# A change to a kernel

A Trainium2 kernel in raw Bass. Each change is traced through the code before it is run; then its result is given, and at the end why.

## The inputs

From the reference program:

~~~python
D_MODEL = 1024
BATCH = 1
SEQ = 512
DEPTH = 2
HEAD_DIM = 64
H_A = D_MODEL // HEAD_DIM
KV_A = 4
G_A = H_A // KV_A
WINDOW_A = 128
BLOCK_A = 128
H_B = D_MODEL // HEAD_DIM
DILATED_GROUPS = ((128, 1), (512, 4), (2048, 16))
N_GROUPS_B = len(DILATED_GROUPS)
BLOCK_B = 64
D_FF = -(-8 * D_MODEL // (3 * 256)) * 256
RMS_EPS = 1e-6
NEG = -1e30
DEPTH_2 = 1
CTX_LEN = 256
GRID_W = 64
H_M = 8
D_HM = 64
W_M = H_M * D_HM
H_R = 8
D_HR = 64
W_R = H_R * D_HR
MIX_W = W_M + W_R
W_LORA = 64
A_LORA = 64
G_LORA = 128
CONV_K = 3
CONV_CH = 2 * W_M + 3 * W_R
SECTION_WIDTHS = (W_M, W_M, W_R, W_R, W_R, W_M, W_M, 4 * H_M, W_LORA, W_LORA, A_LORA, G_LORA)
IN_COLS = sum(SECTION_WIDTHS)
SPLIT_POINTS = tuple(int(v) for v in np.cumsum(SECTION_WIDTHS)[:-1])
CHUNK = 64
N_GROUPS = 4
E_PER_GROUP = 8
N_EXPERTS = N_GROUPS * E_PER_GROUP
TOP_K_IN_GROUP = 2
D_EXPERT = 512
MOE_BLOCK = 256
ALPHA = (2.0 * DEPTH_2) ** 0.25
BETA = (8.0 * DEPTH_2) ** -0.25
DECAY_SCALE = math.exp(-0.5)
def setup_inputs(seed=0):
    out = dict(first_inputs(seed))
    for name, value in second_inputs(seed + 1).items():
        if name != "x":
            out[name + "_2"] = value
    return out
def setup_inputs(seed=0):
    import zlib
    import numpy as np
    out = dict(_drawn_inputs(seed))
    spreads = {}
    factors = {'norm_mix': 3.337,
     'sink_a': 21.344,
     'ctx_2': 3.955,
     'c_ctx_2': 3.542,
     'm_bias_i_2': 14.157,
     'm_bias_f_2': 2.698,
     'm_norm_w_2': 4.641,
     'r_kk_2': 138.409,
     'r_ka_2': 3.158,
     'r_norm_w_2': 4.119,
     'r_norm_b_2': 19.394,
     'ln2_b_2': 2.823,
     'rt_g_b_2': 19.681,
     'rt_e_b_2': 14.563}
    for name, (base, spread) in spreads.items():
        noise = np.random.default_rng([zlib.crc32(name.encode()), seed]).standard_normal(out[name].shape)
        drawn = base * np.exp(spread * noise) if base else spread * noise
        out[name] = jnp.asarray(drawn.astype(out[name].dtype))
    for name, factor in factors.items():
        out[name] = (out[name] * factor).astype(out[name].dtype)
    return out
~~~

## The kernel

This version passes the check below. Parts that the changes do not touch are left out, as marked.

~~~python
from contextlib import ExitStack
import numpy as np
import concourse.bass as bass
from concourse import mybir
F32 = mybir.dt.float32
F32R = mybir.dt.float32r
U32 = mybir.dt.uint32
FLAG = mybir.dt.bfloat16
ALU = mybir.AluOpType
ACT = mybir.ActivationFunctionType
AX = mybir.AxisListType
P = 128
D = 1024
DC = D // P
T = 512
TT = T // P
DH = 64
HEADS = 16
D_FF = -(-8 * D // (3 * 256)) * 256
FC = D_FF // P
BLOCKS = 16
UNIT = BLOCKS * P
RING = 4
EPS = 1e-6
FAR = 1e33
U_QKV_A = 12 * DC // BLOCKS
U_OUT = DC * DC // BLOCKS
U_GATE_UP = FC
# ... lines 29 to 35 stand in the diff
        self.hi_ready, self.lo_ready = hi_ready, lo_ready
        self.at, self.split, self.whole_units = 0, 0, 0
    def arrived(self, pe, j, i):
        n = self.at + i
        pe.wait_ge(self.loaded[n % RING], 16 * (j + (n // RING + 1)))
        return self.ring[n % RING]
    def write_hi(self, act, j, i):
        n = self.at + i
        act.wait_ge(self.loaded[n % RING], 16 * (j + (n // RING + 1)))
        if n >= 2:
            act.wait_ge(self.used, j * RING + (n - 1))
        act.copy(self.hi[n % 2][:, :], self.ring[n % RING][:, :]).then_inc(self.hi_ready, 1)
    def write_hi_by(self, dve, i):
        n = self.at + i
        dve.wait_ge(self.loaded[n % RING], 16 * (n // RING + 1))
        dve.wait_ge(self.used, n - 1)
        dve.tensor_copy(self.hi[n % 2][:, :], self.ring[n % RING][:, :]).then_inc(self.hi_ready, 1)
    def write_lo(self, pool, j, i):
        n = self.at + i
        pool.wait_ge(self.hi_ready, j * RING + (self.split_at(n) + 1))
        pool.tensor_tensor(self.lo[n % RING][:, :], self.ring[n % RING][:, :],
                           self.hi[n % 2][:, :].bitcast(F32), ALU.subtract).then_inc(self.lo_ready, 1)
    def split_at(self, n):
        return n - self.whole_units
    def end(self, units, ahead=0):
        self.at += units
        self.split = ahead
    def parts(self, pe, j, i):
        n = self.at + i
        pe.wait_ge(self.lo_ready, j * RING + (self.split_at(n) + 1))
        return self.hi[n % 2], self.lo[n % RING]
    def halves(self, i):
        n = self.at + i
        return self.hi[n % 2], self.lo[n % RING]
    def load(self, sp, n):
        sp.dma_start(self.ring[n % RING][:, :], self.stream[n]).then_inc(self.loaded[n % RING], 16)
    def feed(self, sp, units, ahead=RING, first=0, rounds=0, between=None):
        def one(j, i):
            n = self.at + i
            sp.wait_ge(self.used, j * RING + (n + 1))
            sp.dma_start(self.ring[n % RING][:, :], self.stream[j * RING + (n + RING)]).then_inc(
                self.loaded[n % RING], 16)
# ... lines 78 to 91 left out
def over(eng, count, step, body, least=2):
    whole = count // step if count // step >= least else 0
    if whole:
        with eng.Fori(0, whole) as j:
# ... lines 96 to 103 left out
class Core:
    def __init__(self, nc):
        self.nc, self.retired = nc, []
    def semaphores(self, name, names):
        fresh = [self.nc.alloc_semaphore(f"{name}_{n}") for n in names]
        if self.retired:
            self.nc.clear_and_free_semaphores(self.retired)
        self.retired = fresh
        return fresh
class Normed:
    NAMES = ("h_hi_ready", "h_lo_ready", "summed", "mean_ready", "root_ready", "rstd_ready", "turned", "columns_ready")
    def __init__(self, ctx, nc, c, x, h, gain, name, columns=0, fresh=False):
        self.c, self.x, self.h, self.gain, self.columns, self.fresh = c, x, h, gain, columns, fresh
        self.squares = ctx.enter_context(nc.sbuf_tensor(f"{name}_squares", [P, 2, T], F32)) if fresh else None
    def names(self):
        return self.NAMES + (Squares.NAMES if self.fresh else ())
    def use(self, semaphores):
        n = len(self.NAMES)
        (self.h_hi_ready, self.h_lo_ready, self.summed, self.mean_ready, self.root_ready, self.rstd_ready, self.turned,
         self.columns_ready) = semaphores[:n]
        if self.fresh:
            self.sq = Squares(self.c, self.x, self.squares, semaphores[n:n + 2])
        return semaphores[len(self.names()):]
    def gain_of(self, k):
        return self.c.cols[:, self.gain + k:self.gain + k + 1]
    def scalar(self, act, k):
        if self.fresh:
# ... lines 131 to 135 left out
    def vector(self, dve, between=None):
        c = self.c
        for k in range(DC):
            dve.wait_ge(self.h_hi_ready, k + 1)
            dve.scalar_tensor_tensor(out=self.h[1][:, k, :], in0=self.x[:, k, :], scalar=self.gain_of(k), in1=self.h[0][:, k, :].bitcast(F32),
                                     op0=ALU.mult, op1=ALU.subtract).then_inc(self.h_lo_ready, 1)
            if k == 6 and not self.fresh:
                self.mean(dve)
        if self.fresh:
            between(dve)
            for k in range(DC):
                self.sq.add(dve, k)
            self.mean(dve)
        dve.wait_ge(self.root_ready, 1)
        dve.reciprocal(c.rstd[:, :], c.rstd[:, :]).then_inc(self.rstd_ready, 1)
        dve.wait_ge(self.rstd_ready, 1)
        if self.columns and not self.fresh:
            self.take_columns(dve)
# ... lines 154 to 162 left out
    def tensor(self, pe):
        if self.fresh:
# ... lines 165 to 173 left out
class Squares:
    NAMES = ("squared", "added_up")
# ... lines 176 to 190 left out
def ffn_stage(nc, c, w, h, x, gain, name, next_gain=None, ahead=1, rows=()):
    with ExitStack() as ctx:
        def sb(n, shape, dt=F32):
            return ctx.enter_context(nc.sbuf_tensor(f"{name}_{n}", shape, dt))
        hidden = sb("hidden_hi", [P, FC, T], F32R), sb("hidden_lo", [P, FC, T], F32R)
        silu, whole = sb("silu", [P, 2, T]), sb("whole", [P, 2, T])
        normed, squares_of = Normed(ctx, nc, c, x, h, gain, name), sb("squares", [P, 2, T])
# ... lines 198 to 202 left out
        gate_done, silu_ready, whole_ready, hidden_hi_ready, hidden_ready, down_done, added = normed.use(rest)
        bank = c.bank
        units = U_GATE_UP + U_DOWN
        with nc.Block() as block:
# ... lines 207 to 218 left out
            def _(pool):
                over(pool, units - w.split + ahead, RING, lambda j, i: w.write_lo(pool, j, w.split + i))
            @block.tensor
            def _(pe):
                def gate_up(first, j, i):
                    unit = w.parts(pe, j, first + i)
                    if first + i >= 2:
                        pe.wait_ge(whole_ready, j * RING + (first + i - 1))
                    for half in range(2):
                        for k in range(DC):
# ... lines 229 to 231 left out
                            m = product(pe, bank[2 * (i % 2) + half][:, :], [part[:, b:b + P] for part in unit],
# ... lines 233 to 239 left out
                for m_ in range(DC):
                    if m_ >= 2:
                        pe.wait_ge(added, m_ - 1)
                    for k in range(FC):
                        b = m_ * FC + k
                        if b % BLOCKS == 0:
                            unit = w.parts(pe, 0, FC + b // BLOCKS)
# ... lines 247 to 249 left out
                        m = product(pe, bank[4 + m_ % 2][:, :], [part[:, q:q + P] for part in unit],
# ... lines 251 to 253 left out
                        elif k == FC - 1:
# ... lines 255 to 261 left out
            def _(act):
                for k in range(DC):
                    normed.scalar(act, k)
                w.write_hi(act, 0, 1)
                normed.root(act)
                def one(j, i):
                    act.wait_ge(gated, j * RING + (i + 1))
                    act.activation(silu[:, i % 2, :], silu[:, i % 2, :], ACT.Silu).then_inc(silu_ready, 1)
                    w.write_hi(act, j, i + 2)
                    act.wait_ge(whole_ready, j * RING + (i + 1))
                    act.copy(hidden[0][:, j * RING + i, :], whole[:, i % 2, :]).then_inc(hidden_hi_ready, 1)
                over(act, FC, RING, one)
                at = FC + 2
                for m_ in range(DC):
                    until = min(units + ahead, FC + (FC * (m_ + 1) - 1) // BLOCKS + 2)
                    for n in range(at, until):
                        w.write_hi(act, 0, n)
# ... lines 279 to 282 left out
            def _(dve):
                normed.vector(dve)
                def one(j, i):
# ... lines 286 to 293 left out
                    dve.tensor_tensor(hidden[1][:, j * RING + i, :], whole[:, i % 2, :], hidden[0][:, j * RING + i, :].bitcast(F32),
                                      ALU.subtract).then_inc(hidden_ready, 1)
# ... lines 296 to 315 left out
class ContextNorm:
    NAMES = ("ctx_summed", "ctx_mean_ready", "ctx_centered", "ctx_squared", "ctx_square_summed", "ctx_var_ready", "ctx_root_ready",
             "ctx_rstd_ready", "ctx_scaled", "ctx_placed", "ctx_hi_ready", "ctx_lo_ready", "ctx_stored")
    def __init__(self, c, src, parts, rows, scale, shift, kept):
        self.c, self.src, self.parts, self.rows, self.scale, self.shift, self.kept = c, src, parts, rows, scale, shift, kept
        self.squares = parts[1][:, :, :].bitcast(F32)
    def use(self, semaphores):
        (self.summed, self.mean_ready, self.centered, self.squared, self.square_summed, self.var_ready, self.root_ready, self.rstd_ready,
         self.scaled, self.placed, self.hi_ready, self.lo_ready, self.stored) = semaphores
    def store(self, sp):
        sp.wait_ge(self.hi_ready, DC)
        sp.dma_start(self.kept[0], self.parts[0][:, :, :].bitcast(F32)).then_inc(self.stored, 16)
        sp.wait_ge(self.lo_ready, DC)
# ... lines 329 to 338 left out
    def center(self, dve):
# ... lines 340 to 342 left out
        for k in range(DC):
            dve.tensor_tensor(self.src[:, k, :], self.src[:, k, :], self.rows[:, 0, :], ALU.subtract).then_inc(self.centered, 1)
# ... lines 345 to 353 left out
    def low(self, dve):
        for k in range(DC):
            dve.wait_ge(self.hi_ready, k + 1)
            dve.tensor_tensor(self.parts[1][:, k, :], self.src[:, k, :], self.parts[0][:, k, :].bitcast(F32), ALU.subtract).then_inc(self.lo_ready, 1)
# ... lines 358 to 364 left out
    def place(self, act):
        for k in range(DC):
            act.wait_ge(self.scaled, k + 1)
            act.activation(self.src[:, k, :], self.src[:, k, :], ACT.Identity, bias=self.shift(k), scale=self.scale(k)).then_inc(self.placed, 1)
            if k >= 1:
                self.high(act, k - 1)
        self.high(act, DC - 1)
    def high(self, act, k):
        act.wait_ge(self.placed, k + 1)
        act.copy(self.parts[0][:, k, :], self.src[:, k, :]).then_inc(self.hi_ready, 1)
def out_stage(nc, c, w, o, parts, x, name, kept=None, context=None):
    BANKS = 7 if context else 8
    with ExitStack() as ctx:
        chunk_done, added, o_hi_ready, o_ready, x_back, squared, added_up, *more = c.semaphores(
            name, ("chunk_done", "added", "o_hi_ready", "o_ready", "x_back", "squared", "added_up") + (ContextNorm.NAMES if context else ()))
        sq = Squares(c, x, ctx.enter_context(nc.sbuf_tensor(f"{name}_squares", [P, 2, T], F32)), (squared, added_up))
        bank = c.bank
        if context:
            context.use(more)
        with nc.Block() as block:
# ... lines 385 to 397 left out
            def _(pool):
                for n in range(w.split, U_OUT):
                    w.write_lo(pool, 0, n)
            @block.scalar
            def _(act):
                for k in range(DC):
                    act.copy(parts[0][:, k, :], o[:, k, :]).then_inc(o_hi_ready, 1)
                w.write_hi(act, 0, 1)
                if context:
                    context.square(act)
                w.write_hi(act, 0, 2)
                w.write_hi(act, 0, 3)
                for m_ in range(DC):
# ... lines 411 to 414 left out
                    if m_ == 6:
                        w.write_hi(act, 0, U_OUT)
# ... lines 417 to 419 left out
            def _(pe):
                for m_ in range(DC):
                    if m_ % 2 == 0:
                        unit = w.parts(pe, 0, m_ // 2)
                    if m_ >= BANKS:
                        pe.wait_ge(added, m_ - BANKS + 1)
                    for k in range(DC):
# ... lines 427 to 429 left out
                        m = product(pe, bank[m_ % BANKS][:, :], [part[:, b:b + P] for part in unit], [part[:, k, :] for part in parts],
                                    k == 0, k == DC - 1)
                    m.then_inc((chunk_done, w.used)[m_ % 2], 1)
# ... lines 433 to 437 left out
            def _(dve):
                for k in range(DC):
                    dve.wait_ge(o_hi_ready, k + 1)
                    dve.tensor_tensor(parts[1][:, k, :], o[:, k, :], parts[0][:, k, :].bitcast(F32), ALU.subtract).then_inc(o_ready, 1)
                if context:
                    context.center(dve)
                if kept is not None:
                    dve.wait_ge(x_back, 16)
                for m_ in range(DC):
                    if m_ % 2 == 0:
                        dve.wait_ge(chunk_done, m_ // 2 + 1)
                    else:
                        dve.wait_ge(w.used, w.at + m_ // 2 + 1)
                    dve.tensor_tensor(x[:, m_, :], x[:, m_, :], bank[m_ % BANKS][:, :], ALU.add).then_inc(added, 1)
                    if m_ >= 1:
                        sq.add(dve, m_ - 1)
                    if m_ == 6:
                        dve.wait_ge(w.lo_ready, w.split_at(w.at + U_OUT))
                        w.write_lo(dve, 0, U_OUT)
                    if context and m_ == 3:
                        context.scale_rows(dve)
                    if context and m_ == 4:
                        context.low(dve)
                sq.add(dve, DC - 1)
    w.end(U_OUT, 1)
def project_a_stage(nc, c, w, h, x, x_of, ident, gain, q, k_, v, scale, constants):
    KVC = 2
    bank = c.bank
# ... lines 466 to 473 stand in the diff
                for k in range(DC):
                    sp.dma_start(x[:, k, :], x_of[:, k, :]).then_inc(c.x_loaded[k], 16)
                w.load(sp, 1)
                sp.dma_start(c.ident[:, :], ident).then_inc(c.ident_loaded, 16)
                for n in range(2, RING):
                    w.load(sp, n)
                sp.dma_start(scale[0], scale[1]).then_inc(scale_loaded, 16)
                for to, of in constants:
                    sp.dma_start(to, of).then_inc(constants_loaded, 16)
                w.feed(sp, U_QKV_A)
# ... lines 484 to 489 stand in the diff
            def _(pe):
# ... lines 491 to 497 stand in the diff
                    if m_ == 5:
                        pe.wait_ge(c.ident_loaded, 16)
                        normed.turn(pe)
                    if m_ >= 4:
                        pe.wait_ge(copied, m_ - 3)
                    for k in range(DC):
                        if m_ == 0:
                            pe.wait_ge(normed.h_lo_ready, k + 1)
                        b = (m_ % 2 * DC + k) * P
                        m = product(pe, bank[m_ % 4][:, :], [part[:, b:b + P] for part in unit], [part[:, k, :] for part in h],
                                    k == 0, k == DC - 1)
                    m.then_inc((chunk_done, w.used)[m_ % 2], 1)
                unit = w.parts(pe, 0, U_QKV_A - 1)
                pe.wait_ge(normed.columns_ready, 1)
                for t in range(TT):
                    for k in range(DC):
                        m = product(pe, bank[4 + t][:, 0:2 * P], [part[:, k, t * P:(t + 1) * P] for part in h],
                                    [part[:, 2 * k * P:2 * (k + 1) * P] for part in unit], k == 0, k == DC - 1)
# ... lines 516 to 524 stand in the diff
                    normed.sq.square(act, k)
                normed.root(act)
                for n in range(2, U_QKV_A):
# ... lines 528 to 534 stand in the diff
                    if m_ == 4:
                        normed.take_columns(dve)
                    if m_ % 2 == 0:
                        dve.wait_ge(chunk_done, m_ // 2 + 1)
                    else:
                        dve.wait_ge(w.used, w.at + m_ // 2 + 1)
                    if m_ < DC:
                        dve.scalar_tensor_tensor(out=q[:, m_, :], in0=bank[m_ % 4][:, :], scalar=scale[0][:, m_:m_ + 1], in1=c.rstd[:, :],
                                                 op0=ALU.mult, op1=ALU.mult).then_inc(copied, 1)
                    else:
                        dve.tensor_tensor(k_[:, m_ - DC, :], bank[m_ % 4][:, :], c.rstd[:, :], ALU.mult).then_inc(copied, 1)
                for t in range(TT):
                    if t < TT - 1:
                        dve.wait_ge(v_done, t + 1)
                    else:
                        dve.wait_ge(w.used, w.at + U_QKV_A)
                    dve.tensor_scalar(v[:, t, :], bank[4 + t][:, 0:2 * P], c.rstd_columns[:, 0, t:t + 1], None, ALU.mult).then_inc(v_copied, 1)
    w.end(U_QKV_A)
ADA_TILES = 4
ADA_WIDE = P // ADA_TILES
class Modulation:
    NAMES = ("cleared", "spread_ready", "pick_ready", "rows_turned", "strips_added", "mod_ready", "mod1_ready")
    def __init__(self, ctx, nc, c, w, cond, bias, mod, mod1):
        def sb(n, shape):
            return ctx.enter_context(nc.sbuf_tensor(f"ada_{n}", shape, F32))
        self.c, self.w, self.cond, self.bias, self.mod, self.mod1 = c, w, cond, bias, mod, mod1
        self.n_out = 6 * DC
        self.groups = U_ADA // 2
        self.spread, self.pick, self.rows = sb("spread", [P, DC, ADA_WIDE]), sb("pick", [P, ADA_WIDE]), sb("rows", [P, self.n_out * P])
    def use(self, semaphores):
        self.cleared, self.spread_ready, self.pick_ready, self.rows_turned, self.strips_added, self.mod_ready, self.mod1_ready = semaphores
# ... lines 566 to 570 left out
    def tensor(self, pe, n):
# ... lines 572 to 575 left out
        unit = self.w.arrived(pe, 0, n)
        for q in range(ADA_TILES):
            m = pe.matmul(self.c.bank[7][q * ADA_WIDE:(q + 1) * ADA_WIDE, :], self.spread[:, n % 2 * ADA_TILES + q, :], unit[:, q * T:(q + 1) * T],
# ... lines 579 to 603 left out
def attention_stage(nc, c, w, items, name, sink, project=None, modulation=None):
# ... lines 605 to 610 left out
    with ExitStack() as ctx:
        def sb(n, shape):
            return ctx.enter_context(nc.sbuf_tensor(f"{name}_{n}", shape, F32))
# ... lines 614 to 621 left out
        if modulation:
            modulation.use(more)
# ... lines 624 to 636 left out
        def PT_parts(i, half):
            at, parts = 0, []
            for place in PT(i, half):
                wide = min(place.shape[-1], items[i].keys - at)
                parts.append((place, at, wide))
                at += wide
            return parts
# ... lines 644 to 652 left out
        with nc.Block() as block:
# ... lines 654 to 661 left out
            if project:
                @block.gpsimd
                def _(pool):
                    for n in range(w.split, project.units):
                        w.write_lo(pool, 0, n)
            @block.tensor
            def _(pe):
                def pair_chunk(pair, j, ks=range(DC)):
                    n = pair * per + j
                    if ks[0] == 0:
# ... lines 672 to 674 left out
                        w.parts(pe, 0, n // 2)
                    unit = w.halves(n // 2)
                    for k in ks:
                        b = (n % 2 * DC + k) * P
                        m = product(pe, project.bank_of(pair, j), [part[:, b:b + P] for part in unit],
# ... lines 680 to 694 left out
                def values(i):
# ... lines 696 to 699 left out
                    for n, parts in enumerate(it.values):
                        for half, (value, t, first, last) in enumerate(parts):
# ... lines 702 to 706 left out
                for i in range(N + LAG + 1):
                    chunks = chunks_after(i)
                    if i < N:
# ... lines 710 to 712 left out
                        for n, parts in enumerate(it.scores):
                            if project and i % in_pair == 0:
                                pe.wait_ge(pair_chunk_copied, i // in_pair * per + 2 * n + 2)
                            for half, to, lhs, rhs, at in parts:
# ... lines 717 to 736 left out
            def _(dve):
# ... lines 738 to 757 left out
                for i in range(N + LAG + 1):
                    if i < N:
# ... lines 760 to 768 left out
                        if sink is not None:
                            at = it.heads[0]
                            dve.tensor_tensor(sunk[:, i, :], sink[:, at:it.heads[1] + 1:it.heads[1] - at], top[:, i, :],
                                              ALU.subtract).then_inc(sink_shifted, 1)
# ... lines 773 to 785 left out
                    if i == N + 1:
                        if project:
                            dve.wait_ge(w.lo_ready, w.split_at(w.at + project.units))
# ... lines 789 to 796 left out
            def _(act):
# ... lines 798 to 805 left out
                for i in range(N + LAG):
# ... lines 807 to 818 left out
                    if i >= LAG:
                        if i - LAG >= 1:
                            act.wait_ge(out_done, i - LAG)
                        for half in HALVES:
                            act.wait_ge(turned, 2 * (i - LAG) + half + 1)
                            for place, at, wide in PT_parts(i - LAG, half):
                                copied = act.copy(probT[:, half, at:at + wide], place[:, 0:wide])
                            copied.then_inc(probT_ready, 1)
# ... lines 827 to 869 left out
class ProjectB:
# ... lines 871 to 875 left out
    def copy(self, eng, w, pair, j, done, copied):
        n = pair * self.chunks + j
        if n % 2 == 0:
            eng.wait_ge(done, n // 2 + 1)
        else:
            eng.wait_ge(w.used, w.at + n // 2 + 1)
        src, dst, rstd = self.bank_of(pair, j), self.qk[pair % 2][:, j, :], self.c.rstd[:, :]
        if j != 1:
            src, rstd = (v.rearrange("p (i r) -> p r i", r=4) for v in (src, rstd))
            dst = dst.rearrange("p (r i) -> p r i", r=4)
        if j % 2 == 0:
            eng.scalar_tensor_tensor(out=dst, in0=src, scalar=self.scale[:, pair:pair + 1], in1=rstd, op0=ALU.mult, op1=ALU.mult).then_inc(copied, 1)
        else:
            eng.tensor_tensor(dst, src, rstd, ALU.mult).then_inc(copied, 1)
def values_b_stage(nc, c, w, h, x, gain, v, dist, constants):
    with ExitStack() as ctx:
        normed = Normed(ctx, nc, c, x, h, gain, "v_b", columns=2)
        whole_dist = ctx.enter_context(nc.sbuf_tensor("whole_dist", [P, TT, WIDE_B], F32))
        copied_act, copied_dve, dist_loaded, dist_ready, constants_loaded = normed.use(c.semaphores(
# ... lines 895 to 897 left out
        with nc.Block() as block:
            @block.sync
            def _(sp):
                sp.dma_start(whole_dist[:, :, :], dist[1]).then_inc(dist_loaded, 16)
                for to, of in constants:
                    sp.dma_start(to, of).then_inc(constants_loaded, 16)
                w.feed(sp, U_V_B)
                sp.wait_ge(constants_loaded, 16 * len(constants))
# ... lines 906 to 910 left out
            def _(pe):
                normed.tensor(pe)
                for n in range(6):
# ... lines 914 to 920 left out
                    for k in range(DC):
                        if k % 4 == 0:
                            unit = w.parts(pe, 0, 2 * n + k // 4)
# ... lines 924 to 933 left out
            def _(act):
# ... lines 935 to 938 left out
                for n in range(6):
# ... lines 940 to 948 left out
                    if n == 2:
                        act.wait_ge(dist_loaded, 16)
                        act.copy(dist[0], whole_dist[:, :, :]).then_inc(dist_ready, 1)
# ... lines 952 to 963 left out
CTX = 256
# ... lines 965 to 975 left out
U_IN_COLUMNS = 14
# ... lines 977 to 983 left out
class Entry:
    NAMES = ("zeroed", "mean_ready", "floor_ready", "power_ready", "power_root_ready", "x_scale_ready", "centered", "squared", "square_summed", "power_turned",
# ... lines 986 to 991 left out
    def use(self, semaphores):
        (self.zeroed, self.mean_ready, self.floor_ready, self.power_ready, self.power_root_ready, self.x_scale_ready, self.centered, self.squared,
         self.square_summed, self.power_turned, self.var_ready, self.var_root_ready, self.scale_ready, self.scaled, self.placed, self.h_hi_ready, self.h_lo_ready,
         self.x_ready, self.loaded, self.stored) = semaphores
    def load(self, sp):
        for to, of in self.loads:
            sp.dma_start(to, of).then_inc(self.loaded, 16)
# ... lines 999 to 1001 left out
    def finish(self, sp):
        sp.wait_ge(self.loaded, 16 * len(self.loads))
# ... lines 1004 to 1012 left out
    def scalar(self, act, between):
# ... lines 1014 to 1023 left out
        for k in range(DC):
# ... lines 1025 to 1027 left out
            act.copy(self.h[0][k][:, CTX:TA], self.z[:, k, :]).then_inc(self.h_hi_ready, 1)
# ... lines 1029 to 1036 left out
    def vector(self, dve, w):
        c = self.c
        dve.tensor_scalar(self.mean, c.bank[7], 1.0 / D, None, ALU.mult).then_inc(self.mean_ready, 1)
        dve.wait_ge(self.mean_ready, 1)
        for k in range(DC):
            dve.scalar_tensor_tensor(out=self.z[:, k, :], in0=self.x[:, k, :], scalar=self.gain(k), in1=self.mean, op0=ALU.mult,
                                     op1=ALU.subtract).then_inc(self.centered, 1)
        dve.tensor_scalar(self.floor, c.bank[6], LN_EPS / D, LN_EPS * EPS, ALU.mult, ALU.add).then_inc(self.floor_ready, 1)
        dve.tensor_scalar(self.x_scale, c.bank[6], 1.0 / D, EPS, ALU.mult, ALU.add).then_inc(self.power_ready, 1)
        w.write_lo(dve, 0, 0)
        dve.wait_ge(self.floor_ready, 1)
        dve.wait_ge(self.square_summed, DC)
        dve.scalar_tensor_tensor(out=self.z_scale, in0=c.bank[4], scalar=1.0 / D, in1=self.floor, op0=ALU.mult, op1=ALU.add).then_inc(self.var_ready, 1)
        dve.wait_ge(self.var_root_ready, 1)
        dve.reciprocal(self.z_scale, self.z_scale).then_inc(self.scale_ready, 1)
        dve.wait_ge(self.scale_ready, 1)
        dve.wait_ge(self.centered, DC)
        def low(k):
            dve.wait_ge(self.h_hi_ready, k + 1)
            dve.tensor_tensor(self.h[1][k][:, CTX:TA], self.z[:, k, :], self.h[0][k][:, CTX:TA].bitcast(F32), ALU.subtract).then_inc(self.h_lo_ready, 1)
        for k in range(DC):
            dve.tensor_tensor(self.z[:, k, :], self.z[:, k, :], self.z_scale, ALU.mult).then_inc(self.scaled, 1)
            if k >= 2:
                low(k - 2)
        low(DC - 2)
        low(DC - 1)
        w.write_lo(dve, 0, 1)
        dve.wait_ge(self.power_root_ready, 1)
        dve.reciprocal(self.c.x_cols, self.c.x_cols).then_inc(self.x_scale_ready, 1)
        dve.wait_ge(self.x_scale_ready, 1)
        dve.tensor_scalar(self.c.x_cols, self.c.x_cols, ALPHA, None, ALU.mult).then_inc(self.x_scale_ready, 1)
ORDER = ([0, 1, 2, 3, 4, 5], [1, 0, 5, 4, 3, 2])
SIDE = (0, 32)
GR = 40
# ... lines 1071 to 1075 left out
def chain_of(eng, sem):
    count = [0]
    def step(ins, wait=True):
        ins.then_inc(sem, 1)
        count[0] += 1
        if wait:
            eng.wait_ge(sem, count[0])
# ... lines 1083 to 1085 left out
class Gates:
# ... lines 1087 to 1090 left out
        self.low, self.b, self.m, g.inter, self.reset = (buffer(n, i) for i, n in enumerate(("low", "bm", "m", "inter", "reset")))
        self.small = nc.alloc_sbuf_tensor_at("gates_small", [GR, 2, TAT], F32, offset=at + 4 * TA * 5)
        g.bm, g.rows = self.b, (self.low, self.reset, self.m)
    def use(self, semaphores):
        (self.dve_step, self.neg_ready, self.exp_ready, self.ln_ready, self.pre_ready, self.post_ready, self.turned, self.cleared) = semaphores
# ... lines 1096 to 1106 left out
    def begin(self, dve):
        self.step = chain_of(dve, self.dve_step)
        low, b, lf = self.of(self.low), self.of(self.b), self.u.lf[0:GR, :]
        dve.wait_ge(self.cleared, 6)
        self.step(dve.tensor_scalar(low, lf, 0.0, None, ALU.min))
        dve.scalar_tensor_tensor(out=b, in0=low, scalar=2.0, in1=lf, op0=ALU.mult, op1=ALU.subtract).then_inc(self.neg_ready, 1)
    def rates(self, dve):
        low = self.of(self.low)
# ... lines 1115 to 1127 left out
    def edges(self, dve):
        low, b, m = (self.of(x) for x in (self.low, self.b, self.m))
# ... lines 1130 to 1166 left out
def project_in_stage(nc, c, w, h, u, pads, entry, gates, constants):
    items = PROJECTED
    VALUE_BANKS = [c.bank[n] for n in (6, 7, 0, 1, 2, 3)]
    chunk_done, copied, convolved, v_copied_act, v_copied_dve, silu_done, ones_written, constants_loaded, blank, *rest = c.semaphores(
# ... lines 1171 to 1180 left out
    def complete(eng, n):
        if ends[n]:
            eng.wait_ge(w.used, w.at + n // 2 + 1)
        else:
            eng.wait_ge(chunk_done, sum(not e for e in ends[:n + 1]))
# ... lines 1186 to 1189 left out
    with nc.Block() as block:
        @block.sync
        def _(sp):
# ... lines 1193 to 1197 left out
            for to, of in constants:
                sp.dma_start(to, of).then_inc(constants_loaded, 16)
            sp.wait_ge(constants_loaded, 16 * len(constants))
# ... lines 1201 to 1210 left out
        def _(pe):
# ... lines 1212 to 1216 left out
            unit = w.parts(pe, 0, 0)
            pe.wait_ge(entry.loaded, 16 * len(entry.loads))
# ... lines 1219 to 1221 left out
            for k in range(DC):
                pe.wait_ge(entry.h_lo_ready, k + 1)
                for n in range(2):
                    mm = block(n, unit, k, lat(n), latent)
                    if k == DC - 1:
                        mm.then_inc(w.used if ends[n] else chunk_done, 1)
            for n, (kind, m) in enumerate(items):
                if n < 2:
                    continue
                if n % 2 == 0:
                    unit = w.parts(pe, 0, n // 2)
                if n == 3:
                    pe.wait_ge(entry.power_root_ready, 1)
                if n >= 4:
                    pe.wait_ge(copied, n - 3)
                parts = [(lat(n), latent)] + ([(con(n), context)] if kind == "conv" and not latent_only(m) else [])
# ... lines 1238 to 1240 left out
                mm.then_inc(w.used if ends[n] else chunk_done, 1)
            pe.wait_ge(copied, len(items) - 1)
            for k in range(DC):
                if k % 4 == 0:
                    unit = w.parts(pe, 0, U_IN_COLUMNS + k // 4)
# ... lines 1246 to 1250 left out
            pe.wait_ge(copied, len(items))
            gates.tensor(pe, c)
        @block.scalar
        def _(act):
# ... lines 1255 to 1261 left out
            act.wait_ge(entry.loaded, 16 * len(entry.loads))
# ... lines 1263 to 1356 left out
def gates_stage(nc, c, u, g, constants):
    cols_copied, spread, spread_copied, constants_loaded = c.semaphores("gates", ("cols_copied", "spread", "spread_copied", "constants_loaded"))
# ... lines 1359 to 1386 left out
def mlstm_stage(nc, c, u, g, hsum):
    with ExitStack() as ctx:
        def sb(n, shape):
            return ctx.enter_context(nc.sbuf_tensor(f"ml_{n}", shape, F32))
# ... lines 1391 to 1566 left out
def rwkv_prepare_stage(nc, c, u, r, f, rates_of, mask_loads, ident, begun):
    N = 2 * MC
    RB = 2
    with ExitStack() as ctx:
        def sb(n, shape):
            return ctx.enter_context(nc.sbuf_tensor(f"rp_{n}", shape, F32))
# ... lines 1573 to 1600 left out
        def halves(x):
            return x.rearrange("p (h j) t -> p h j t", h=2)
# ... lines 1603 to 1841 left out
def rwkv_stage(nc, c, r, f, masks, hsum, mixed, mo, room):
    with ExitStack() as ctx:
        def sb(n, shape, dt=F32):
            return ctx.enter_context(nc.sbuf_tensor(f"rw_{n}", shape, dt))
# ... lines 1846 to 1864 left out
        fresh = c.semaphores("rw", [f"{n}{d}" for n in names for d in both] + ["norm_step", "var_ready", "root_ready", "normed", "turned", "mixed",
                                                                               "x_taken", "root_inverted"])
        loaded = fresh[0:2], fresh[2:4]
# ... lines 1868 to 1870 left out
        norm_step, var_ready, root_ready, normed, turned, mixed_ready, x_taken, root_inverted = fresh[2 * len(names):]
# ... lines 1872 to 2335 left out
class HeadNorm:
    NAMES = ("hn_heads_ready", "hn_summed", "hn_centered", "hn_squared", "hn_square_summed", "hn_var_ready", "hn_root_ready", "hn_rstd_ready",
# ... lines 2338 to 2344 left out
    def use(self, semaphores):
        n = len(self.NAMES)
        (self.heads_ready, self.summed, self.centered, self.squared, self.square_summed, self.var_ready, self.root_ready, self.rstd_ready,
         self.gain_ready, self.spread, self.shift_ready, self.scaled, self.gained, self.mixed_ready, self.x_back) = semaphores[:n]
        return semaphores[n:]
# ... lines 2350 to 2366 left out
    def vector(self, dve):
        c = self.c
        for m in range(MC):
            dve.wait_ge(self.summed, m + 1)
            dve.scalar_tensor_tensor(out=self.y[m], in0=c.bank[6 + m % 2], scalar=-1.0 / DH, in1=self.y[m], op0=ALU.mult, op1=ALU.add).then_inc(self.centered, 1)
        dve.tensor_copy(self.heads.rearrange("p m (a q) -> p (m a) q", a=2),
                        c.ident[:, 0:P:16].unsqueeze(2).broadcast_to([P, 2 * MC, DH])).then_inc(self.heads_ready, 1)
        dve.wait_ge(self.square_summed, MC)
        dve.tensor_scalar(self.rstd[:, :], c.bank[5], 1.0 / DH, GN_EPS, ALU.mult, ALU.add).then_inc(self.var_ready, 1)
        for m in range(MC - 2):
            self.shift(dve, m)
        dve.wait_ge(self.root_ready, 1)
        dve.reciprocal(self.rstd[:, :], self.rstd[:, :]).then_inc(self.rstd_ready, 1)
        for m in range(MC - 2, MC):
            self.shift(dve, m)
        dve.wait_ge(self.centered, MC)
        for m in range(MC):
            dve.wait_ge(self.spread, m + 1)
            dve.tensor_tensor(self.y[m], self.y[m], c.bank[6 + m % 2], ALU.mult).then_inc(self.scaled, 1)
            dve.wait_ge(self.scaled, m + 1)
            dve.wait_ge(self.gain_ready, m + 1)
            dve.tensor_tensor(self.y[m], self.y[m], self.gain[:, m, :], ALU.mult).then_inc(self.gained, 1)
            dve.wait_ge(self.gained, m + 1)
            dve.wait_ge(self.shift_ready, m + 1)
            dve.tensor_tensor(self.y[m], self.y[m], self.bonus[:, m, :], ALU.add).then_inc(self.mixed_ready, 1)
# ... lines 2392 to 2402 left out
class RowNorm:
    NAMES = ("norm_step", "measured", "root_ready")
    def __init__(self, sb, steps):
        self.parts, self.stats, self.rstd, self.eps = sb("norm_parts", [P, 2, 6]), sb("norm_stats", [P, steps, 2]), sb("norm_rstd", [P, steps]), sb("norm_eps", [P, 1])
    def use(self, semaphores):
        self.norm_step, self.measured, self.root_ready = semaphores[:3]
        return semaphores[3:]
# ... lines 2410 to 2412 left out
    def vector(self, dve, n, src, mid, dst, scale, shift):
        for i in range(2):
            self.step(dve.bn_stats(self.parts[:, i, :], src[:, i * T:(i + 1) * T]), i == 1)
        dve.bn_aggr(self.stats[:, n, :], self.parts[:, :, :].rearrange("p i s -> p (i s)")).then_inc(self.measured, 1)
        dve.wait_ge(self.measured, n + 1)
        dve.scalar_tensor_tensor(out=mid, in0=src, scalar=self.stats[:, n, 0:1], in1=scale, op0=ALU.subtract, op1=ALU.mult)
        dve.wait_ge(self.root_ready, n + 1)
        self.step(dve.reciprocal(self.rstd[:, n:n + 1], self.rstd[:, n:n + 1]))
        return dve.scalar_tensor_tensor(out=dst, in0=mid, scalar=self.rstd[:, n:n + 1], in1=shift, op0=ALU.mult, op1=ALU.add)
# ... lines 2422 to 2425 left out
def route_stage(nc, c, w, o, x, kept, g, bonus, rows, hT, consts, loads, route, tokens, tail_loads, tail_loaded, tail_rows, pair_rows, out, places):
    NR = E_GROUPS + EXPERTS
    rt, rt_bias, iota, earlier, pairs = consts
    with ExitStack() as ctx:
        def sb(n, shape, dt=F32):
            return ctx.enter_context(nc.sbuf_tensor(f"rt_{n}", shape, dt))
        L, flags = sb("L", [P, TT, EXPERTS]), sb("flags", [P, 2, P], FLAG)
        normed, h = route.normed, route.tokens
# ... lines 2434 to 2438 left out
        turn_of, low, high = sb("turn_of", [P, 2, TT]), sb("low", [P, 2, TT]), sb("high", [P, 2, TT])
# ... lines 2440 to 2445 left out
        fresh = c.semaphores("route", list(RowNorm.NAMES) + list(HeadNorm.NAMES) + [
# ... lines 2447 to 2458 left out
        before, total = counts[:, 0:TT * EXPERTS], counts[:, TT * EXPERTS:]
        logits, SLOTS_AT = c.bank[2][:, 0:TT * NR], c.bank[1][:, 0:2 * P]
        TURN = c.wide[0], c.wide[2]
        with nc.Block() as block:
# ... lines 2463 to 2483 left out
            def _(pe):
                def tile(t, halves, first_k, last_k):
                    for k in range(first_k, last_k):
                        if k >= MC:
                            pe.wait_ge(head.mixed_ready, k - MC + 1)
                        unit = w.arrived(pe, 0, k // 2)
# ... lines 2490 to 2702 left out
class Tail:
# ... lines 2704 to 2740 left out
    def vector(self, dve):
        gate, scale, shift = self.rows
        def combine(t):
            low, high = slice(0, T), slice(T, D)
            first, second, x = self.both[t][:, 0, :], self.both[t][:, 1, :], self.x[:, t, :]
            dve.wait_ge(self.loaded[t], 16)
            dve.wait_ge(self.grown, t + 1)
            dve.scalar_tensor_tensor(out=x[:, high], in0=second[:, high], scalar=self.route.share[:, t, 1:2], in1=x[:, high],
                                     op0=ALU.mult, op1=ALU.add).then_inc(self.combined, 1)
            dve.wait_ge(self.shared, t + 1)
            dve.scalar_tensor_tensor(out=first[:, low], in0=second[:, low], scalar=self.route.share[:, t, 1:2], in1=first[:, low],
                                     op0=ALU.mult, op1=ALU.add).then_inc(self.combined, 1)
            dve.wait_ge(self.combined, 3 * t + 1)
            dve.tensor_tensor_reduce(x[:, high], x[:, high], first[:, high], 1.0, 0.0, ALU.add, ALU.add, self.sums[:, t, 1:2]).then_inc(self.summed, 1)
            dve.wait_ge(self.combined, 3 * t + 2)
            dve.tensor_tensor(first[:, low], first[:, low], gate[:, low], ALU.mult).then_inc(self.combined, 1)
            dve.wait_ge(self.combined, 3 * t + 3)
            dve.tensor_tensor_reduce(x[:, low], x[:, low], first[:, low], 1.0, 0.0, ALU.add, ALU.add, self.sums[:, t, 0:1]).then_inc(self.summed, 1)
            dve.wait_ge(self.summed, 2 * t + 2)
            dve.tensor_scalar(self.neg[:, t:t + 1], self.sums[:, t, 0:1], self.sums[:, t, 1:2], -1.0 / D, ALU.add, ALU.mult).then_inc(self.mean_ready, 1)
        def finish(t):
            y = self.both[t][:, 1, :]
            dve.wait_ge(self.mean_ready, t + 1)
            dve.scalar_tensor_tensor(out=y, in0=self.x[:, t, :], scalar=self.neg[:, t:t + 1], in1=scale, op0=ALU.add, op1=ALU.mult).then_inc(self.finished, 1)
            dve.wait_ge(self.root_ready, t + 1)
            dve.reciprocal(self.rstd[:, t:t + 1], self.rstd[:, t:t + 1]).then_inc(self.finished, 1)
            dve.wait_ge(self.finished, 2 * t + 2)
            for cols in [slice(0, D)] if t < TT - 1 else [slice(0, T), slice(T, D)]:
                dve.scalar_tensor_tensor(out=y[:, cols], in0=y[:, cols], scalar=self.rstd[:, t:t + 1], in1=shift[:, cols],
                                         op0=ALU.mult, op1=ALU.add).then_inc(self.placed, 1)
        for t in range(TT):
            combine(t)
            if t >= 1:
                finish(t - 1)
        finish(TT - 1)
# ... lines 2776 to 2954 left out
    def vector(dve):
        dve.memset(tail.eps[:, :], LN_EPS)
        dve.memset(begun[:, 1:2], 0.0).then_inc(high_read, 1)
        dve.wait_ge(rows_loaded, 16 * 3)
        def x_part(e, s):
            dve.wait_ge(x_hi_ready, e + (s + 1))
            dve.tensor_tensor(x_lo[s % 2][:, :], XT[:, :], x_hi[s % 2][:, :].bitcast(F32), ALU.subtract).then_inc(x_ready, 1)
        def step(e, j2, s):
            if 1 <= s < EXPERTS:
                for n in range(2):
                    lo(dve, e, down_at(s - 1, n))
            if s < EXPERTS:
                dve.wait_ge(silu_ready, e + (s + 1))
                dve.wait_ge(unit_used, U_EXPERT * e + (gate_up_at(s, 3) + 1))
                dve.tensor_tensor(hidden[:, :], silu[:, :], UP[:, :], ALU.mult).then_inc(hidden_ready, 1)
            if s < EXPERTS - 1:
                lo(dve, e, gate_up_at(s + 1, 0))
                x_part(e, s + 1)
                lo(dve, e, gate_up_at(s + 1, 1))
                lo(dve, e, gate_up_at(s + 1, 2))
            elif s == EXPERTS - 1:
                for n in range(2):
                    lo(dve, e, down_at(s, n))
            if s >= 1:
                g = s - 1
                dve.wait_ge(unit_used, U_EXPERT * e + (down_at(g, 1) + 1))
                dve.wait_ge(scattered[g % 2], 8 * e + 16 * (g // 2 + 1))
                dve.tensor_tensor(results[:, g % 2, T:D], DOWN[1][:, :], tail_rows[0][:, T:D], ALU.mult).then_inc(high_read, 1)
            if s < EXPERTS - 1:
                lo(dve, e, gate_up_at(s + 1, 3))
            if s < EXPERTS:
                dve.wait_ge(h_hi_ready, e + (s + 1))
                dve.tensor_tensor(h_lo[:, :], HT[:, :], h_hi[:, :].bitcast(F32), ALU.subtract).then_inc(h_ready, 1)
        with dve.Fori(0, rounds_of(dve)) as r:
            x_part(EXPERTS * r, 0)
            for n in range(2, 4):
                lo(dve, EXPERTS * r, n)
            steps(dve, r, step)
            for n in range(2):
                lo(dve, EXPERTS * r + EXPERTS, n)
        tail.vector(dve)
# ... lines 2996 to 2999 left out
def load_stage(nc, pairs, name):
    done = nc.alloc_semaphore(name)
# ... lines 3002 to 3009 left out
def second_block(nc, c, w, a, x, mod, mod1, mod_rows, ctx_parts, out, upto, dump):
    with ExitStack() as block_ctx:
        def sb(n, shape, dt=F32):
            return block_ctx.enter_context(nc.sbuf_tensor(n, shape, dt))
# ... lines 3014 to 3017 left out
        route.normed = nc.alloc_sbuf_tensor_at("y2", [P, TT, D], F32, offset=kept_at)
# ... lines 3019 to 3021 left out
        def at(part, which=0, plus=False):
            return lambda k: (mod1 if plus else mod)[:, part * DC + k, which:which + 1]
        with ExitStack() as mixer_ctx:
            def sm(n, shape, dt=F32):
                return mixer_ctx.enter_context(nc.sbuf_tensor(n, shape, dt))
# ... lines 3027 to 3041 left out
            with ExitStack() as in_ctx:
                def si(n, shape, dt=F32):
                    return in_ctx.enter_context(nc.sbuf_tensor(n, shape, dt))
# ... lines 3045 to 3050 left out
                with ExitStack() as m_ctx:
                    def smm(n, shape, dt=F32):
                        return m_ctx.enter_context(nc.sbuf_tensor(n, shape, dt))
# ... lines 3054 to 3058 left out
                    with ExitStack() as p_ctx:
                        def sp_(n, shape, dt=F32):
                            return p_ctx.enter_context(nc.sbuf_tensor(n, shape, dt))
# ... lines 3062 to 3136 left out
def first_block(nc, c, w, a, x, mod, mod1, mod_rows, ctx_parts, upto, dump):
    with ExitStack() as first:
        h = tuple(first.enter_context(nc.sbuf_tensor(n, [P, DC, T], F32R)) for n in ("h_hi", "h_lo"))
        w.hi = [first.enter_context(nc.sbuf_tensor(f"unit_hi{i}", [P, UNIT], F32R)) for i in range(2)]
        c.rstd, c.squares = (first.enter_context(nc.sbuf_tensor(n, [P, T], F32)) for n in ("rstd", "squares"))
        c.rstd_columns = first.enter_context(nc.sbuf_tensor("rstd_columns", [P, 4, TT], F32))
        with ExitStack() as layer:
            def sl(n, shape):
                return layer.enter_context(nc.sbuf_tensor(n, shape, F32))
# ... lines 3146 to 3154 left out
            parts = [layer.enter_context(nc.sbuf_tensor(f"ctx_{n}", [P, DC, CTX], F32R)) for n in ("hi", "lo")]
            context = ContextNorm(c, ctx_in, parts, layer.enter_context(nc.sbuf_tensor("ctx_rows", [P, 3, CTX], F32)),
# ... lines 3157 to 3165 left out
        with ExitStack() as layer:
            def sl(n, shape, dt=F32):
                return layer.enter_context(nc.sbuf_tensor(n, shape, dt))
# ... lines 3169 to 3182 left out
def program(nc, a, out, upto=99, dump=None):
    with ExitStack() as ctx:
        def sb(n, shape, dt=F32):
            return ctx.enter_context(nc.sbuf_tensor(n, shape, dt))
        c = Core(nc)
        ring, lo = [], []
# ... lines 3189 to 3193 left out
        c.wide = [ctx.enter_context(nc.psum_tensor(f"wide{i}", [P, 1024], F32)) for i in range(4)]
# ... lines 3195 to 3202 left out
        w = Weights(ring, a["weights"], [nc.alloc_semaphore(f"loaded{i}") for i in range(RING)],
                    nc.alloc_semaphore("used"), nc.alloc_semaphore("unit_hi_ready"), nc.alloc_semaphore("unit_lo_ready"), units)
# ... lines 3205 to 3292 left out
def mixer_constants():
# ... lines 3294 to 3299 left out
    before = [i[:, None] < i[None, :], i[:, None] > i[None, :]]
# ... lines 3301 to 3308 left out
    for k in range(LEVELS - 1):
        in_block = i[:, None] >> (k + 1) == i[None, :] >> (k + 1)
        high, low = i[:, None] >> k & 1, i[None, :] >> k & 1
# ... lines 3312 to 3368 left out
~~~

## The check

Each version is built for the chip and then run in the instruction-level simulator with its race detector on. The run must end, and the outputs must be finite and agree with the reference within bounds. A version can fail by a data race, a semaphore race, a deadlock, NaN or inf, wrong values, a read of memory that it has not written, or a refusal by the build. The simulator fills memory that was never written with NaN and refuses most reads of bytes that still belong to an earlier tile.

## Change 1, to the kernel above

~~~diff
--- before.py
+++ after.py
@@ -29,7 +29,7 @@
 U_DOWN = FC * DC // BLOCKS
 U_V_B = 3 * DC * DC // BLOCKS
 U_QK_B = 3
-WARM_UP = 24
+WARM_UP = 19
 class Weights:
     def __init__(self, ring, stream, loaded, used, hi_ready, lo_ready, units):
         self.ring, self.stream, self.loaded, self.used, self.units = ring, stream, loaded, used, units
@@ -466,8 +466,10 @@
     with ExitStack() as ctx:
         normed = Normed(ctx, nc, c, x, h, gain, "proj_a", columns=1, fresh=True)
         fresh = c.semaphores("proj_a", normed.names() + ("chunk_done", "copied", "v_done", "v_copied", "scale_loaded",
-                                                        "constants_loaded"))
-        chunk_done, copied, v_done, v_copied, scale_loaded, constants_loaded = normed.use(fresh)
+                                                        "constants_loaded", "half_hi_ready", "half_lo_ready"))
+        chunk_done, copied, v_done, v_copied, scale_loaded, constants_loaded, half_hi_ready, half_lo_ready = normed.use(fresh)
+        first_hi, first_lo = w.halves(0)
+        first_unit, low, high = w.ring[0], slice(0, UNIT // 2), slice(UNIT // 2, UNIT)
         with nc.Block() as block:
             @block.sync
             def _(sp):
@@ -484,6 +486,9 @@
                 sp.wait_ge(constants_loaded, 16 * len(constants))
             @block.gpsimd
             def _(pool):
+                pool.wait_ge(w.hi_ready, 1)
+                pool.wait_ge(half_lo_ready, 1)
+                pool.tensor_tensor(first_lo[:, high], first_unit[:, high], first_hi[:, high].bitcast(F32), ALU.subtract).then_inc(w.lo_ready, 1)
                 for n in range(2, U_QKV_A):
                     w.write_lo(pool, 0, n)
             @block.tensor
@@ -491,7 +496,12 @@
                 for n in range(WARM_UP):
                     pe.matmul(bank[7][:, 0:P], c.ones[:, :], c.ones[:, :], start=True, stop=True)
                 for m_ in range(DC + KVC):
-                    if m_ % 2 == 0:
+                    if m_ == 0:
+                        pe.wait_ge(half_lo_ready, 1)
+                        unit = w.halves(0)
+                    elif m_ == 1:
+                        unit = w.parts(pe, 0, 0)
+                    elif m_ % 2 == 0:
                         unit = w.parts(pe, 0, m_ // 2)
                     if m_ == 3:
                         normed.tensor(pe)
@@ -516,9 +526,12 @@
                     m.then_inc(v_done if t < TT - 1 else w.used, 1)
             @block.scalar
             def _(act):
-                w.write_hi(act, 0, 0)
+                act.wait_ge(w.loaded[0], 16)
+                act.copy(first_hi[:, low], first_unit[:, low]).then_inc(half_hi_ready, 1)
                 act.wait_ge(c.cols_loaded, 16)
                 for k in range(DC):
+                    if k == 2:
+                        act.copy(first_hi[:, high], first_unit[:, high]).then_inc(w.hi_ready, 1)
                     normed.scalar(act, k)
                 w.write_hi(act, 0, 1)
                 for k in range(DC):
@@ -528,7 +541,8 @@
                     w.write_hi(act, 0, n)
             @block.vector
             def _(dve):
-                w.write_lo(dve, 0, 0)
+                dve.wait_ge(half_hi_ready, 1)
+                dve.tensor_tensor(first_lo[:, low], first_unit[:, low], first_hi[:, low].bitcast(F32), ALU.subtract).then_inc(half_lo_ready, 1)
                 normed.vector(dve, lambda eng: w.write_lo(eng, 0, 1))
                 dve.wait_ge(scale_loaded, 16)
                 for m_ in range(DC + KVC):
~~~

### Trace

1. The hunks, in order.
 - `WARM_UP` goes from 24 to 19: fewer dummy matmuls into `bank[7][:, 0:P]`.
 - `project_a_stage` gains semaphores `half_hi_ready` and `half_lo_ready`, aliases `first_hi, first_lo = w.halves(0)` and `first_unit`, and slices `low` (0:1024) and `high` (1024:2048).
 - Pool gains a subtract into `first_lo[:, high]`, incrementing `w.lo_ready`.
 - PE waits on `half_lo_ready` at `m_ == 0` and calls `w.parts(pe, 0, 0)` at `m_ == 1`.
 - ACT copies unit 0 in two halves: the low one increments `half_hi_ready`, and the high one, at `k == 2`, increments `w.hi_ready`.
 - DVE writes only `first_lo[:, low]`, incrementing `half_lo_ready`. Its `w.write_lo(eng, 0, 1)` inside `normed.vector` stays.

2. Warm-up. The dummy matmuls each use start=True and stop=True on ones, and nothing waits on them. A count of 19 instead of 24 changes time only. The bank and the operands are the same.

3. New names. `w.halves(0)` with `w.at = 0` gives `hi[0]` and `lo[0]`, and `ring[0]` is the slot that load 0 fills. `normed.use(fresh)` returns the tail of the list, which now has eight names for eight targets: chunk_done, copied, v_done, v_copied, scale_loaded, constants_loaded and the two new ones. The unpacking fits.

4. Slices against the matmul. PE uses `b = (m_ % 2 * DC + k) * P`. At m_=0, b runs 0 to 896 and the last read ends at 1024, all in `low`. At m_=1, b runs 1024 to 1920 and ends at 2048, all in `high`. Does m_=0 touch an unwritten byte? It waits for `half_lo_ready` 1, raised by the DVE subtract, which itself waited for `half_hi_ready` 1 from ACT. Both halves of the operand pair are therefore written before m_=0.

5. Load of unit 0. ACT runs `act.wait_ge(w.loaded[0], 16)` before both copies. DVE gets the load through `half_hi_ready`, and Pool through `w.hi_ready` 1, raised by the high copy, which sits behind that same wait on ACT. Pool reads SBUF only, and the DVE and Pool writes into `first_lo` are disjoint columns. The operands have the same form as those of `write_lo`, so they add no new dtype or memory.

6. Reuse of unit 0's buffers. `feed` refills `ring[0]` after `used` 1, and `write_hi` for n=2 overwrites `hi[0]` after `used` 1. `used` 1 comes from the last matmul of m_=1. If the m_=1 wait really covers the Pool subtract, all readers of unit 0 are finished by then: DVE through `half_lo_ready`, Pool through `lo_ready`. That condition is the next question.

7. Who increments `w.lo_ready`, and with what value? Before the change DVE did units 0 and 1, giving 1 and 2 from one in-order queue, and Pool began at n=2. Now the increments are:
 - Pool, unit 0 high half: after `hi_ready >= 1` and `half_lo_ready >= 1`.
 - DVE, unit 1: `write_lo` waits for `hi_ready >= 0 * RING + (1 + 1)` = 2.
 - Pool, n=2: after `hi_ready >= 3`.
 Two engines now contribute the first two counts.

8. Does something make the DVE increment come after Pool's first one? Tracing back from DVE's unit 1:
 - On DVE: `half_hi_ready` 1, its own low subtract, eight waits `h_hi_ready` 1 to 8, then `between(dve)`. With `fresh=True` the `k == 6` mean is skipped.
 - `hi_ready` 2 comes from ACT's `w.write_hi(act, 0, 1)`. For n=1 it waits only for `loaded[1]`, since `n >= 2` is false.
 - Ahead of it on ACT are the two unit-0 copies, `cols_loaded`, and eight `normed.scalar` calls, whose fresh body is left out. They produce `h_hi_ready`.
 In this printed chain nothing waits on `lo_ready`, on Pool or on a PE result. Pool's subtract and DVE's unit 1 share only ancestors: `hi_ready` 1 and `half_lo_ready`. They are concurrent.

9. What does PE's wait at m_=1 then mean? `w.parts(pe, 0, 0)` is `pe.wait_ge(self.lo_ready, 0 + (0 + 1))`, that is `lo_ready >= 1`. If Pool is slow, the sequence can be: ACT high copy gives `hi_ready` 1, ACT `write_hi` of unit 1 gives 2, DVE's unit 1 subtract raises `lo_ready` from 0 to 1, and PE proceeds. PE would then read `lo[0][:, 1024:2048]` while Pool is still writing it. The wait can be met by either increment, and one of them protects the wrong buffer.

10. Does likely timing close it? By the Trainium skill's GPSIMD reference, a two-input Pool op costs about 2.6 cycles per element at 1.2 GHz, so 1024 columns take about 2.2 us plus dispatch. ACT still has six `normed.scalar` calls of 512 columns and a 2048-column copy before `hi_ready` 2. Pool normally wins, so the values would likely be right. That is not an order: the same skill's overview says the engines run in parallel and synchronize only through semaphores.

11. Was the old handover from DVE to Pool equally loose? Pool's n=2 needs `hi_ready` 3. ACT issues `write_hi` for n=2 after `normed.root(act)`. The root body is left out, but `vector` calls `self.mean(dve)` after `between(dve)`, and the root needs that mean. So unit 2 stood behind DVE's unit 1. Similarly, `out_stage` puts `dve.wait_ge(w.lo_ready, w.split_at(w.at + U_OUT))` before a DVE `write_lo` that follows Pool's, and the attention stage has such a wait too. The new Pool-to-DVE handover at unit 0 has no counterpart on DVE before `write_lo(eng, 0, 1)`.

12. Later counts. PE's m_=2 waits for `lo_ready >= 2`, which needs both unordered increments and so is sound: Pool n=2 follows Pool's unit 0 and, by step 11, DVE's unit 1. The total stays one increment per unit, so no later stage loses a count. Only the threshold 1 is ambiguous.

13. Deadlock. Pool waits on ACT and DVE, DVE's half waits on ACT, ACT's high copy waits on nothing new, and PE waits on DVE and then on `lo_ready`. There is no cycle. In this stage `hi_ready` is still raised by ACT alone.

14. Weighing. Data, slices and waits on the low half hold. The one fault is that `lo_ready >= 1` on PE can be met by Pool's unit 0 or DVE's unit 1, with no printed line ordering them. The resulting exposure of `first_lo[:, high]` is a data race behind the same cause, but the ambiguous wait is met first. The race detector is expected to report a semaphore race on `unit_lo_ready`. The remaining doubt is the omitted fresh body of `normed.scalar` and how strictly unordered increments are judged when the usual timing is benign.

Verdict before the run: it fails with a semaphore race (chance of passing: 12 in 100).

### Result

The version failed with a semaphore race.

~~~text
SemaphoreRace: DVE (I-581) increments semaphore 106:unit_lo_ready from 1 to 2 and is not ordered after PE (I-176)'s wait for it >= 1, which can be met by Pool (I-112) (incremented it to 1) and also by this update: on hardware the wait may pass after either.
~~~

## Trying a fix

Step 9 found it: PE's `lo_ready >= 1` (I-176) is meant for Pool's high half (I-112), but DVE's unit 1 increment (I-581) can meet it. The repair must order that increment after Pool's, and a DVE wait before `write_lo` does so, keeping the count.

~~~diff
--- before.py
+++ after.py
@@ -544,5 +544,8 @@
                 dve.wait_ge(half_hi_ready, 1)
                 dve.tensor_tensor(first_lo[:, low], first_unit[:, low], first_hi[:, low].bitcast(F32), ALU.subtract).then_inc(half_lo_ready, 1)
-                normed.vector(dve, lambda eng: w.write_lo(eng, 0, 1))
+                def second_low(eng):
+                    eng.wait_ge(w.lo_ready, w.split_at(w.at) + 1)
+                    w.write_lo(eng, 0, 1)
+                normed.vector(dve, second_low)
                 dve.wait_ge(scale_loaded, 16)
                 for m_ in range(DC + KVC):
~~~

DVE can raise `lo_ready` to 2 only after Pool has raised it to 1, so PE's wait at `m_ == 1` means the high half is written. Pool's first subtract needs only `hi_ready` 1 and DVE's earlier `half_lo_ready`, so no cycle appears, and no count or space changes. Pool's unit 2 likely still follows DVE's unit 1 through the root. A second race hidden behind this one is the remaining risk. Chance of passing: 91 in 100.

The patched version passed the check.

The run confirms that no race, deadlock or wrong value remains in the simulator; the patched version was not run on a chip. The patch cures the fault and keeps the split. "The repair must order that increment after Pool's" is too strong: ordering it after PE's wait would also close the race, though that was not run. It gives up the overlap of DVE's unit 1 subtract with Pool's high-half subtract. "Pool's unit 2 likely still follows DVE's unit 1 through the root" guesses at the left-out `normed.root`. The `WARM_UP` hunk was not tested alone.

## Why change 1 failed

The message reports DVE's increment as not ordered after PE's wait. The whole rule is wider: a wait for a count may not be open to an increment other than the one it counted, unless that increment is ordered after the wait or after the counted one. Before the change DVE wrote units 0 and 1 from one in-order queue, so 1 always meant unit 0.

The result on a chip could be wrong: the Trainium skill's overview says engines synchronize only through semaphores, so with a late Pool, PE could read the high half of `lo[0]` unfinished. That order was not run.

The trace in hindsight. The verdict before the run was right. Steps 7 to 9 decided it. Step 10's timing recounts: 1024 columns at 2.6 cycles and 1.2 GHz is about 2.2 us, and the run did see Pool first. Step 11 and the part of step 12 built on it rest on the left-out bodies of `normed.root` and `mean`; step 8 rests partly on the left-out `normed.scalar`. The result settles both doubts of step 14: nothing hidden orders the pair, and the detector objects even when Pool comes first. The exposed read of `first_lo[:, high]` that step 14 names is closed in the patched version by the same added wait.

To carry over. When one unit's work is split so that a second engine raises a shared counting semaphore, check for every threshold waited on that each increment the wait does not count is ordered after the wait or after the increments it counts, since the single queue that ordered the counts before no longer does.
